# A change to a kernel

A Trainium2 kernel in Tile. Each change is traced through the code before it is run; then its result is given, and at the end why.

## The inputs

From the reference program:

~~~python
D_MODEL = 1024
BATCH = 1
SEQ = 256
DEPTH = 1
GRID_W = 64
N_MEM = 256
EPS = 1e-6
ATT_HEADS = 8
ATT_KV_HEADS = 2
ATT_HEAD_DIM = 64
ATT_WIDTH = ATT_HEADS * ATT_HEAD_DIM
KV_WIDTH = ATT_KV_HEADS * ATT_HEAD_DIM
ROPE_THETA = 10000.0
Q_BLOCK = 128
SGU_GROUPS = 4
SGU_WIDTH = 512
SGU_GROUP_CH = SGU_WIDTH // SGU_GROUPS
SGU_CHUNK = 128
IN_COLS = ATT_WIDTH + 2 * KV_WIDTH + 2 * SGU_WIDTH + 2 * D_MODEL
X_HEADS = 4
X_HEAD_DIM = 128
X_WIDTH = X_HEADS * X_HEAD_DIM
N_GROUPS = 4
EXPERTS_PER_GROUP = 4
N_EXPERTS = N_GROUPS * EXPERTS_PER_GROUP
TOP_K = 2
D_EXPERT = 512
DEPTH_2 = 2
N_MIXERS = 4
HEADS_PER_GROUP = 4
GROUP_WIDTH = D_MODEL // N_MIXERS
HD = GROUP_WIDTH // HEADS_PER_GROUP
MIX_WIDTH = N_MIXERS * GROUP_WIDTH
NSA_HEADS = HEADS_PER_GROUP
NSA_CMP_LEN = 32
NSA_CMP_STRIDE = 16
NSA_CMP_HIDDEN = 4 * HD
NSA_SEL_LEN = 64
NSA_TOPK = 16
NSA_WINDOW = 512
DIFF_HEADS = HEADS_PER_GROUP
DIFF_QK_DIM = HD // 2
DIFF_V_DIM = HD
GLA_HEADS = HEADS_PER_GROUP
HG_DK = HD
def setup_inputs(seed=0):
    out = dict(first_inputs(seed))
    for name, value in second_inputs(seed + 1).items():
        if name != "x":
            out[name + "_2"] = value
    return out
def setup_inputs(seed=0):
    import zlib
    import numpy as np
    out = dict(_drawn_inputs(seed))
    spreads = {}
    factors = {'nsa_qk_gain_2': 3.591,
     'diff_qk_gain_2': 3.562,
     'gla_norm_2': 2.947,
     'hgrn_norm_2': 3.634,
     'ple_norm_2': 19.249,
     'diff_lambda_2': 2.776,
     'diff_norm_2': 4.055}
    for name, (base, spread) in spreads.items():
        noise = np.random.default_rng([zlib.crc32(name.encode()), seed]).standard_normal(out[name].shape)
        drawn = base * np.exp(spread * noise) if base else spread * noise
        out[name] = __import__('jax').numpy.asarray(drawn.astype(out[name].dtype))
    for name, factor in factors.items():
        out[name] = (out[name] * factor).astype(out[name].dtype)
    return out
~~~

## The kernel

This version passes the check below. Parts that the changes do not touch are left out, as marked.

~~~python
import math
from contextlib import ExitStack, contextmanager
from functools import partial
from types import SimpleNamespace
import numpy as np
import concourse.bass as bass
import concourse.tile as tile
from concourse import mybir
from concourse._compat import with_exitstack
F32 = mybir.dt.float32
F32R = mybir.dt.float32r
BF16 = mybir.dt.bfloat16
# ... lines 13 to 19 left out
D = 1024
# ... lines 21 to 44 left out
        same = (r[:, None] // (2 * lv)) == (r[None, :] // (2 * lv))
# ... lines 46 to 93 left out
def _layout(i):
# ... lines 95 to 117 left out
    gu = np.stack([i["w_gate"][0], i["w_up"][0]], 1).reshape(16, 2, 2, 4, 128, 512)
# ... lines 119 to 146 left out
    gu = np.stack([i["moe_w_gate_2"][0], i["moe_w_up_2"][0]], 1).reshape(8, 2, 2, 4, 128, 7, 512)
# ... lines 148 to 161 left out
    def tile(self, shape, dt, name, tag=None, **k):
        return (self.first if (tag or name) in self.early else self.rest).tile(shape, dt, name=name, tag=tag or name, **k)
class _Prog:
    def __init__(self, ctx, tc, io, dump):
        self.tc, self.nc, self.io, self.dump_to = tc, tc.nc, io, dump
# ... lines 167 to 175 left out
        self.sp = None
        pairs = [pool(f"ps{n}", 2, space=PSUM) for n in range(3)]
        ones = [pool(f"ps{n}", 1, space=PSUM) for n in (3, 4)]
        self.psA = _Banks(pairs[0], pairs[1])
        self.psB = _Banks(pairs[2])
# ... lines 181 to 188 left out
        self.ss_n, self.gates = 0, []
        self.side = []
        self.late, self.last_split = [], None
        self.first_norm = False
        self.gcols = self.cp.tile([128, 10, 8], F32, name="gcols")
# ... lines 194 to 202 left out
    def phase(self, name, hl, raw=0, early=(), whole=False, **counts):
        self.counts = counts
        with ExitStack() as ctx:
            pool = lambda n, bufs: ctx.enter_context(self.tc.tile_pool(name=name + n, bufs=bufs))
            first, dead = self.raws, early and pool("_e", 2)
            if raw:
                self.raws = [pool("_r", raw)] * raw + first
            if whole:
                self.raws = self.raws + self.hls
            if hl:
                self.hl = self.hls + [pool("_w", hl)] * hl
            self.sp = _Tiles(early, dead, pool("", 2))
            self.turn_of = self.turn_hl = 0
            yield
            self.raws, self.hl = first, self.hls
        self.sp = None
# ... lines 219 to 224 left out
    def t8(self, name, dt=F32):
        return self.sp.tile([128, 2048], dt, name=name, tag="t8", bufs=self.counts["t8"])
# ... lines 227 to 229 left out
        return self.sp.tile(shape, dt, name=name, tag=tag, bufs=self.counts[tag])
    def bank(self, pool, name):
        return pool.take(name)
# ... lines 233 to 254 left out
    def load_ahead(self, *aps):
        for ap in aps:
            w = self.base.tile([128, 2048], F32, name="raw")
            self.nc.sync.dma_start(w[:, :ap.shape[1]], ap)
            self.ahead.append(w)
# ... lines 260 to 276 left out
        tiles = [self.split(w[:, i * n:(i + 1) * n]) for i in range(2)]
        self.run_late()
        def at(k, c0=0, c1=cols):
# ... lines 280 to 282 left out
    def later(self, chunks, do):
        self.late.append([chunks, do])
    def run_late(self, whole=False):
        due, self.late = self.late, []
        for n, do in due:
            if whole or n <= 1:
                for ins in do():
                    self.behind((ins,), (self.last_split[0 if ins.ins.engine == mybir.EngineType.Activation else 1],))
            else:
                self.late.append([n - 1, do])
    def behind(self, ins, last):
        for i, to in zip(ins, last):
            if not to:
                continue
            self.tc.add_manual_dep(i.ins, to.ins.name, mybir.DependencyInfo(
                mybir.DependencyClass.NoSync, mybir.DependencyReason.DATA), reason="issue order")
# ... lines 299 to 303 left out
    def warm(self, n):
        ps = self.bank(self.psC, "ps_w")
        for _ in range(n):
            ins = self.nc.tensor.matmul(ps, self.still, self.still[:, None, :].to_broadcast([128, 4, 128]), start=True, stop=True)
            self.behind((ins,), (self.mm_ins,))
# ... lines 309 to 314 left out
    def rsqrt(self, dst, src, mul, add, n, pool=False):
# ... lines 316 to 331 left out
    def squares(self, c, n, ts=(0, 1)):
        w = D // n
        for t in ts:
            ins = self.nc.scalar.activation(self.junk[:, :w], self.x[:, t, c * w:(c + 1) * w], AF.Square,
                                            accum_out=self.ss[:, t, c:c + 1])
        self.ss_n = n
        return ins
    def scaled(self, x, ss):
        rs = self.sp.tile([128, 2], F32, name="rs")
        self.rsqrt(rs, ss, 1.0 / D, EPS, 2)
        return self.scale_by(x, rs)
    def scale_by(self, x, rs):
        nc = self.nc
        xs = self.t8("xs").rearrange("p (t d) -> p t d", t=2)
        for c in range(2):
            sl = slice(c * 512, (c + 1) * 512)
# ... lines 348 to 357 left out
    def rms_x(self):
        return self.scaled(self.x, self.sum_x())
    def rstd_x(self):
        rs = self.sp.tile([128, 2], F32, name="rs")
        self.rsqrt(rs, self.sum_x(), 1.0 / D, EPS, 2)
        return rs
# ... lines 364 to 368 left out
    def split_evac(self, hi, lo, src, scale=None):
# ... lines 370 to 372 left out
        return (nc.scalar.activation(hi, src, AF.Identity, scale=scale),
                nc.vector.scalar_tensor_tensor(lo, src, scale, hi.bitcast(F32), op0=ALU.mult, op1=ALU.subtract))
    def transposed(self, xs, gain, pool=None, tag="t8"):
        nc = self.nc
        hi, lo = (self.tn(tag, "xt" + n, [128, 8, 256], F32R) for n in "hl")
        pool = pool or self.psA
        for k2 in range(4):
            ps = self.bank(pool, "ps_tr").rearrange("p (k t) -> p k t", k=2)
            for k in range(2):
                for t in range(2):
                    nc.tensor.transpose(ps[:, k, t * 128:(t + 1) * 128],
                                        xs[:, t, (2 * k2 + k) * 128:(2 * k2 + k + 1) * 128], self.ident)
            for k in range(2):
                kk = 2 * k2 + k
                ins = self.split_evac(hi[:, kk], lo[:, kk], ps[:, k], gain[:, kk:kk + 1])
        self.gates, self.tr_ins = [()] * 2 + [ins] * 8, ins
        return hi, lo
    def part_out(self, w, ps, xt, k0, n, g, first, last):
# ... lines 391 to 395 left out
        if last:
            xs = self.x[:, :, g * 256:(g + 1) * 256]
# ... lines 398 to 400 left out
        ps = self.bank(pool, name).rearrange("p (c t) -> p c t", c=2)
# ... lines 402 to 416 left out
        ps = self.turned(lambda c, t: pr[:, t, c * 128:(c + 1) * 128], "ps_p", self.psS)
# ... lines 418 to 420 left out
    def mixer1(self):
        nc, io = self.nc, self.io
# ... lines 423 to 501 left out
        def rotate():
            qk = v.qk
            ssq = self.sp.tile([128, 2, 10], F32, name="ssq")
            for t in range(2):
                sq = self.sp.tile([128, 10, 64], F32, name="sq", bufs=1)
# ... lines 507 to 512 left out
            for t in range(2):
                sq = self.sp.tile([128, 10, 64], F32, name="sq", bufs=1)
# ... lines 515 to 536 left out
        def head(h):
# ... lines 538 to 548 left out
            for k in range(2):
                for i, a in enumerate((v.p_t, p_t)):
                    sl = slice(64 * i, 64 * i + 64)
                    nc.tensor.matmul(o[sl], v.v[:, k, sl], a[:, k], start=k == 0, stop=k == 1)
            self.split_evac(v.ot[0][:, p], v.ot[1][:, p], o)
        def unit_mix(g2):
# ... lines 555 to 568 left out
            sl = slice(2 * g2, 2 * g2 + 2)
# ... lines 570 to 576 left out
        def merge(mm):
# ... lines 578 to 586 left out
            nc.vector.scalar_tensor_tensor(tmp, v.gates[g][:, m], 1.0, ps, op0=ALU.add, op1=ALU.mult)
            nc.vector.tensor_tensor(tmp[:, 0], tmp[:, 0], tmp[:, 1], op=ALU.add)
            nc.scalar.activation(v.mg[0][:, mm], tmp[:, 0], AF.Copy, scale=0.5)
            nc.vector.scalar_tensor_tensor(v.mg[1][:, mm], tmp[:, 0], 0.5, v.mg[0][:, mm].bitcast(F32),
                                           op0=ALU.mult, op1=ALU.subtract)
        def out(g, i):
            if i == 0:
# ... lines 594 to 596 left out
                v.out.append((w, self.bank(self.psA, "ps_r").rearrange("p (t c) -> p t c", t=2)))
            w, ps = v.out[g]
            self.part_out(self.split(w[:, i * 1024:(i + 1) * 1024]), ps, v.mg, 4 * i, 4, g, i == 0, i == 1)
        def cross_norm():
            self.warm(16)
            v.xt = self.transposed(self.rms_x(), self.gcols[:, 1])
        def cross_q(g):
# ... lines 604 to 606 left out
            nc.scalar.mul(v.q_t[:, 2 * g:2 * g + 2], cols_of(v.xt, io["w_cq"][g], "ps_cq"), 128 ** -0.5)
# ... lines 608 to 616 left out
        def cross_out(i):
            if i == 0:
                v.wc = [self.load(io["w_co"][g].rearrange("p k c -> p (k c)")) for g in range(2)]
                v.pc = [[self.bank(self.psA, "ps_co") for t in range(2)] for g in range(2)]
            for g in range(2):
                w = self.split(v.wc[g][:, i * 1024:(i + 1) * 1024])
                for t in range(2):
# ... lines 624 to 626 left out
                    if i == 1:
                        xs = self.x[:, t, g * 512:(g + 1) * 512]
                        nc.vector.tensor_tensor(xs, xs, v.pc[g][t], op=ALU.add)
                        self.squares(g, 2, (t,))
        steps = dict(mn=mem_norm, xn=norm, ln=unit_norm, tb=tables, ro=rotate, tq=turn_qk, cn=cross_norm)
# ... lines 632 to 642 left out
    def load_consts(self):
        nc, io = self.nc, self.io
        o, w = _COFF["ident"]
        nc.sync.dma_start(self.ident, io["consts"][:, o:o + w])
        nc.sync.dma_start(self.gcols, io["gcols"].rearrange("p (n k) -> p n k", k=8))
    def load_x(self):
        nc, io = self.nc, self.io
# ... lines 650 to 655 left out
    def logits(self, gain, wr, n, xt):
        nc = self.nc
        xt = xt.rearrange("p (k t) -> p k t", k=8)
        lg = self.bank(self.psB, "ps_lg")[:, :2 * n].rearrange("p (t n) -> p t n", t=2)
        for k2 in range(4):
            ps = self.turned(lambda c, t: self.x[:, t, (2 * k2 + c) * 128:(2 * k2 + c + 1) * 128], "ps_tr", self.psA)
            self.xt_ins = (
                nc.scalar.activation(xt[:, 2 * k2], ps[:, 0], AF.Identity, scale=gain[:, 2 * k2:2 * k2 + 1]),
                nc.vector.tensor_scalar(xt[:, 2 * k2 + 1], ps[:, 1], gain[:, 2 * k2 + 1:2 * k2 + 2], None, op0=ALU.mult))
            for k in (2 * k2, 2 * k2 + 1):
                for t in range(2):
                    nc.tensor.matmul(lg[:, t], xt[:, k, t * 128:(t + 1) * 128], wr[:, k], start=k + t == 0, stop=k + t == 8)
# ... lines 668 to 670 left out
    def fill(self, n=1):
        for _ in range(n):
            if self.side:
                self.side.pop(0)()
# ... lines 675 to 707 left out
        ps = self.bank(self.psC, "ps_rk")[:, :2 * n].rearrange("p (t n) -> p t n", t=2)
        before = self.c("before").bitcast(BF16)
# ... lines 710 to 715 left out
    def split_rows(self, rs):
        nc = self.nc
        h = self.sp.tile([128, 2, D], F32R, name="xsh", bufs=1)
        l = self.sp.tile([128, 2, D], F32R, name="xsl", bufs=1)
        for t in range(2):
            for c in range(2):
                sl = slice(c * 512, (c + 1) * 512)
                hi = nc.scalar.activation(h[:, t, sl], self.x[:, t, sl], AF.Copy, scale=rs[:, t:t + 1])
                if t + c == 0:
                    self.behind((hi,), self.xt_ins)
        def low(t, c, last=None):
            sl = slice(c * 512, (c + 1) * 512)
            ins = nc.vector.scalar_tensor_tensor(l[:, t, sl], self.x[:, t, sl], rs[:, t:t + 1], h[:, t, sl].bitcast(F32),
                                                 op0=ALU.mult, op1=ALU.subtract)
            self.behind((ins,), (last,))
            return ins
        return (h, l), low, hi
    def gate_splits(self, rows, low, ev):
        self.last_ev = ev[7]
        self.gates = [(rows, low), (rows, ev[0][1]), (rows, ev[2][1]), (ev[1][0], ev[4][1]), (ev[4][0], ev[6][1]), ev[7]]
    def tokens_of(self, mask, n):
        ps = self.bank(self.psC, "ps_ct")[:, :n]
        for t in range(2):
            self.nc.tensor.matmul(ps, self.c("before").bitcast(BF16)[:, 128:], mask[:, t], start=t == 0, stop=t == 1)
        return ps
    def overflow_flag(self, cnt, rows):
        nc = self.nc
        m = self.small("cnt", 1)
        nc.vector.tensor_reduce(m, cnt, axis=AX.X, op=ALU.max)
# ... lines 745 to 751 stand in the diff
        some = nc.values_load(flag[0:1, 0:1])
        raws, self.raws, ahead, self.ahead = self.raws, [r for r in self.raws if r not in (self.base, self.hls[0])], self.ahead, []
        with tc.If(some > 0):
            idr = self.sp.tile([128, 128], F32R, name="idr", bufs=1)
            nc.vector.tensor_copy(idr, self.ident)
            xt = self.t8("xo").rearrange("p (k t) -> p k t", k=8)
            for k in range(8):
                ps = self.bank(self.psC, "ps_xo")[:, :256]
                for t in range(2):
                    for h in range(2):
                        nc.tensor.matmul(ps[:, t * 128:(t + 1) * 128], parts[h][:, t, k * 128:(k + 1) * 128], idr,
                                         start=h == 0, stop=h == 1)
                nc.scalar.activation(xt[:, k], ps, AF.Identity, scale=gain[:, k:k + 1])
# ... lines 765 to 767 left out
            with tc.For_i(0, n, 1) as e:
                oc = self.sp.tile([128, 2], F32, name="oc")
                nc.sync.dma_start(oc, ov[bass.ds(e, 1)].rearrange("o p t -> (o p) t"))
                y = [self.bank(self.psA, "ps_oy") for _ in range(4)]
                for f in range(nf):
                    acc = []
                    for a, pool in ((0, self.psB), (1, self.psC)):
                        self.turn_of = 0
                        w = [self.load(gu(e, f, a, c)).rearrange("p (k c) -> p k c", k=4) for c in range(2)]
                        pss = [self.bank(pool, "ps_og").rearrange("p (m t) -> p m t", m=2) for _ in range(2)]
                        for m in range(4):
                            for k in range(8):
                                nc.tensor.matmul(pss[m // 2][:, m % 2], w[k // 4][:, k % 4, m * 128:(m + 1) * 128], xt[:, k],
                                                 start=k == 0, stop=k == 7)
                        acc.append(pss)
                    ht = self.t8("hto")[:, :1024].rearrange("p (k t) -> p k t", k=4)
                    for m in range(2):
                        sl = slice(2 * m, 2 * m + 2)
                        nc.scalar.activation(ht[:, sl], acc[0][m], AF.Silu)
                        nc.vector.tensor_tensor(ht[:, sl], ht[:, sl], acc[1][m], op=ALU.mult)
                    for c in range(2):
                        w = self.load(down(e, f, c))
                        for q, k, h, r in self.down_parts(w, nf, c):
                            for t in range(2):
                                nc.tensor.matmul(y[2 * t + h], ht[:, k, t * 128:(t + 1) * 128], r,
                                                 start=f == 0 and k == 0, stop=f == nf - 1 and k == 3)
                for t in range(2):
# ... lines 795 to 801 stand in the diff
        for q in range(4):
            part = w[:, q * 512:(q + 1) * 512]
            yield (q, q, c, part) if nf == 1 else (q, 2 * c + q // 2, q % 2, part)
    def moe1(self):
        nc, io = self.nc, self.io
        gain = self.gcols[:, 3]
        rs = self.rstd_x()
        self.once = [self.t8("x_t")]
        ps = self.logits(gain, self.w_r[0], 20, self.once[0])
        lg = self.small("lg", 2, 20)
        for t in range(2):
            nc.vector.scalar_tensor_tensor(lg[:, t], ps[:, t], rs[:, t:t + 1], self.b_r, op0=ALU.mult, op1=ALU.add)
        parts, low, rows = self.split_rows(rs)
# ... lines 815 to 822 left out
        for t in range(2):
            ins = nc.vector.scalar_tensor_tensor(groups(mask)[:, t], r[:, t, 1:], 1.5, selb[:, t], op0=ALU.is_lt, op1=ALU.mult)
# ... lines 825 to 833 left out
        comb = self.small("comb", 2, 16)
        nc.vector.tensor_tensor(groups(comb), w4[:, :, None, :].to_broadcast(sh), groups(mask), op=ALU.mult)
        self.dump("comb", comb)
        y = [self.bank(self.psA, "ps_y") for _ in range(4)]
        st = {}
        def places(g):
            oh = self.sp.tile([128, 2, 4, 64], F32R, name="oh")
            for t in range(2):
                nc.vector.tensor_tensor(oh[:, t], self.c("slots")[:, None, :64].to_broadcast([128, 4, 64]),
                                        rk[:, t, 4 * g:4 * g + 4, None].to_broadcast([128, 4, 64]), op=ALU.is_equal)
            st["oh", g] = oh
            st["xe", g] = self.t8("xe").rearrange("p (k e s) -> p k e s", k=8, e=4)
        def gather(g, k):
            oh, xe = st["oh", g], st["xe", g]
            ps = self.bank(self.psC if g else self.psG, "ps_ga")[:, :256].rearrange("p (e s) -> p e s", e=4)
            for n, (t, h) in enumerate((t, h) for t in range(2) for h in range(2)):
                nc.tensor.matmul(ps, parts[h][:, t, k * 128:(k + 1) * 128], oh[:, t], start=n == 0, stop=n == 3)
            if k % 2:
                nc.vector.tensor_scalar(xe[:, k], ps, gain[:, k:k + 1], None, op0=ALU.mult)
            else:
                nc.scalar.activation(xe[:, k], ps, AF.Identity, scale=gain[:, k:k + 1])
        def turn(j):
            oh = st["oh", j // 2][:, :, 2 * (j % 2):2 * (j % 2) + 2].rearrange("p t e s -> p t (e s)").bitcast(F32)
            ps = self.bank(self.psC, "ps_oh")
            for t in range(2):
                nc.tensor.transpose(ps[:, t * 128:(t + 1) * 128], oh[:, t], self.ident)
            for t in range(2):
                nc.tensor.matmul(ps[:, 256:258], oh[:, t], comb[:, t, 2 * j:2 * j + 2], start=t == 0, stop=t == 1)
            oht = self.sp.tile([128, 256], F32R, name="oht", bufs=3)
            cw = self.sp.tile([128, 1], F32, name="cw", bufs=3)
            nc.scalar.copy(oht, ps[:, :256])
            for b in range(2):
                r = slice(64 * b, 64 * b + 64)
                nc.scalar.copy(cw[r], ps[r, 256 + b:257 + b])
            st["oht", j] = oht, cw
        def products(ps, xs, aps, first=True, last=True):
            ws = [self.load_halves(ap) for ap in aps]
            for k in range(4):
                for b in range(2):
                    nc.tensor.matmul(ps[64 * b:64 * b + 64], xs(k, b), ws[b][k // 2][:, k % 2 * 512:(k % 2 + 1) * 512],
                                     start=first and k == 0, stop=last and k == 3)
        def up(j, a):
            xe = st["xe", j // 2]
            ps = self.bank(self.psB, "ps_gu")
            for c in range(2):
                products(ps, lambda k, b: xe[:, 4 * c + k, 2 * (j % 2) + b], [io["w_gu1"][2 * j + b, a, c] for b in range(2)],
                         c == 0, c == 1)
                self.fill(2)
# ... lines 882 to 886 left out
        def hidden(j):
# ... lines 888 to 891 left out
            nc.scalar.copy(ht.rearrange("p f s -> p (f s)"), pt)
            st["ht", j] = ht
        def down(j):
            ht = st["ht", j]
            for c in range(2):
                ps = self.bank(self.psC, "ps_d")
                products(ps, lambda k, b: ht[:, k, 64 * b:64 * b + 64], [io["w_d1"][2 * j + b, c] for b in range(2)])
                o = [self.sp.tile([128, 512], F32R, name="oe" + n) for n in "hl"]
# ... lines 900 to 911 left out
        flag = self.overflow_flag(self.tokens_of(mask, 16), 64)
        def second(j):
            up(j, 1)
            self.side.append(partial(turn, j))
            if j == 7:
                self.fill(99)
            if j < 6 and j % 2 == 0:
                places(j // 2 + 1)
                self.side += [partial(gather, j // 2 + 1, k) for k in range(8)]
        def first(j):
            if j % 2 == 0:
                self.fill(99)
            up(j, 0)
        parts_of = {"u": first, "v": second, "h": hidden, "d": down, "s": scatter}
# ... lines 926 to 929 left out
        for t in range(2):
            for c in range(2):
                xs = self.x[:, t, c * 512:(c + 1) * 512]
                nc.vector.tensor_tensor(xs, xs, y[2 * t + c], op=ALU.add)
                self.squares(c, 2, (t,))
        w = io["w_in2_0"].rearrange("g p k c -> g p (k c)")
        self.load_ahead(io["g_final"].broadcast_to([128, D]), w[3], w[4], w[5])
        self.overflow(flag, parts, gain, comb, (rk, 64 - 1000.5), 16, 1,
                      lambda e, f, a, c: io["w_gu1"][bass.ds(e, 1), a, c].rearrange("o p k c -> (o p) (k c)"),
                      lambda e, f, c: io["w_d1"][bass.ds(e, 1), c].rearrange("o p k c -> (o p) (k c)"))
        self.dump("x3", self.x)
    def norm2(self, l, gain):
        nc = self.nc
        if not self.first_norm:
            self.warm(16)
            return self.transposed(self.rms_x(), gain)
        self.first_norm, x = False, self.x
        self.warm(16)
        g = self.load(self.io["g_final"].broadcast_to([128, D]), D)
        ss = self.sum_x()
        rs, rq = (self.sp.tile([128, 2], F32, name="rs") for _ in range(2))
        self.rsqrt(rs, ss, 1.0 / D, EPS, 2)
        for c in range(2):
            for t in range(2):
                sl = slice(c * 512, (c + 1) * 512)
                nc.vector.tensor_tensor(x[:, t, sl], x[:, t, sl], g[:, sl], op=ALU.mult)
                nc.scalar.activation(self.junk[:, :512], x[:, t, sl], AF.Square, accum_out=self.ss[:, t, c:c + 1])
        su = self.sp.tile([128, 2], F32, name="ss")
        nc.vector.tensor_reduce(su, self.ss[:, :, :2], axis=AX.X, op=ALU.add)
        nc.vector.tensor_tensor(rq, rs, rs, op=ALU.mult)
        nc.vector.tensor_tensor(su, su, rq, op=ALU.mult)
        self.rsqrt(rq, su, 1.0 / D, EPS, 2)
        nc.vector.tensor_tensor(rq, rq, rs, op=ALU.mult)
        xs = self.scale_by(x, rq)
        xt = self.transposed(xs, gain)
        for c in range(2):
            for t in range(2):
                sl = slice(c * 512, (c + 1) * 512)
                nc.gpsimd.tensor_scalar(x[:, t, sl], x[:, t, sl], rs[:, t:t + 1], None, op0=ALU.mult)
        return xt
    def head_rstd(self, name, x, d, pool=True):
# ... lines 971 to 973 left out
        for t in range(2):
            sq = self.sp.tile([128, 512], F32, name="hsq", tag="pr", bufs=3)
# ... lines 976 to 980 left out
    def mixer2(self, l):
        nc, io = self.nc, self.io
# ... lines 983 to 995 left out
        xt = self.norm2(l, self.gcols[:, 4 + 3 * l])
# ... lines 997 to 1089 left out
        def gates():
# ... lines 1091 to 1191 left out
        def to_mix(c2):
# ... lines 1193 to 1200 left out
            sl = slice(2 * c2, 2 * c2 + 2)
            self.split_evac(v.mix[0][:, sl], v.mix[1][:, sl], ps)
        def out(g, m):
# ... lines 1204 to 1207 left out
            w, bank, parts, n = v.out[g]
# ... lines 1209 to 1227 left out
    def linear_attention(self, qt, kt, b):
        nc = self.nc
        at = self.sp.tile([128, 8, 3, 128], F32, name="at", tag="at", bufs=1)
        zs, xk = [], []
        for _ in range(2):
# ... lines 1233 to 1240 left out
        def fill_z(z, e, lv, first=False):
            sl = slice(0, lv) if first else slice(lv, 2 * lv)
# ... lines 1243 to 1325 left out
    def compressed(self, l, k2, pos, cw2, gc, q_t, ng, out):
        nc, io = self.nc, self.io
        ps = self.bank(self.psD, "ps_ch").rearrange("p (j c) -> p j c", j=2)
# ... lines 1329 to 1341 left out
        nc.scalar.copy(hid, ps)
        hv = self.sp.tile([128, 2, 4, 32], F32, name="hv", bufs=1)
        self.zero(hv)
        yield
        ps = self.bank(self.psD, "ps_cht")[:, :128].rearrange("p (j c n) -> p j c n", j=2, c=2)
# ... lines 1347 to 1350 left out
        th = self.sp.tile([128, 2, 2, 15], F32, name="hth", bufs=1)
        nc.scalar.activation(th, ps[:, :, :, :15], AF.Tanh, scale=0.5)
        nc.vector.scalar_tensor_tensor(hk, th[:, 0], 1.0, ps[:, 0, :, :15], op0=ALU.add, op1=ALU.mult)
        for c in range(2):
            sh = [128, 4, 15]
            nc.vector.scalar_tensor_tensor(hv[:, c, :, :15], th[:, 1, c, None].to_broadcast(sh), 1.0,
                                           ps[:, 1, c, None, :15].to_broadcast(sh), op0=ALU.add, op1=ALU.mult)
        ps = self.bank(self.psD, "ps_cc")
# ... lines 1359 to 1364 left out
        for h in range(4):
            nc.scalar.copy(vc[32 * h:32 * h + 32, h], ps[32 * h:32 * h + 32, 64:128])
# ... lines 1367 to 1374 left out
        yield
        ps = self.bank(self.psD, "ps_kct")
        nc.tensor.transpose(ps[:, :15], kc.rearrange("p a d -> p (a d)"), self.ident[:15, :15])
        for a in range(2):
            r = slice(64 * a, 64 * a + 64)
            nc.scalar.activation(kct[r, a, :15], ps[r, :15], AF.Identity, scale=gc[r, 3:4])
# ... lines 1381 to 1383 left out
        ps = self.bank(self.psD, "ps_cs")[:, :128].rearrange("p (t h n) -> p t h n", t=2, h=4)
# ... lines 1385 to 1401 left out
        yield
        ps = self.bank(self.psD, "ps_pc")
# ... lines 1404 to 1406 left out
        nc.scalar.copy(pct, ps[:, :256])
        ps = self.bank(self.psD, "ps_co").rearrange("p (c t) -> p c t", c=2)
        for c in range(2):
            nc.tensor.matmul(ps[:, c], vc[:, 2 * c:2 * c + 2].rearrange("p h d -> p (h d)"), pct, start=True, stop=True)
        nc.vector.tensor_tensor(out, out, ps, op=ALU.add)
        yield
# ... lines 1413 to 1420 left out
    def sparse_head(self, q_t, k_t, ng, h):
# ... lines 1422 to 1444 left out
        for br in range(2):
# ... lines 1446 to 1448 left out
            nc.scalar.copy(pts[:, br], ps[:, :3])
        return pts
    def diff_head(self, l, q_t, k_t, lam):
# ... lines 1452 to 1457 left out
        self.behind((nc.vector.tensor_tensor(lm, l4[:, :, 0], l4[:, :, 1], op=ALU.mult),), self.tr_ins[1:])
# ... lines 1459 to 1462 left out
        def head(h):
# ... lines 1464 to 1466 left out
            for c in range(2):
# ... lines 1468 to 1476 left out
                for t in range(2):
                    sl = slice(t * 128, t * 128 + 128 * (t + 1))
                    m = mx[:, 2 * c + t:2 * c + t + 1]
                    nc.vector.tensor_reduce(m, sc[:, sl], axis=AX.X, op=ALU.max, negate=True)
                    nc.scalar.activation(pr[:, sl], sc[:, sl], AF.Exp, bias=m, accum_out=sm[:, 2 * c + t:2 * c + t + 1])
# ... lines 1482 to 1484 left out
            pts = self.sp.tile([128, 2, 3, 128], F32, name="dpt", tag="pt", bufs=3)
            for c in range(2):
                p = prs[c]
                nc.scalar.mul(p[:, :128], p[:, :128], sm[:, 2 * c:2 * c + 1])
                nc.vector.tensor_scalar(p[:, 128:], p[:, 128:], sm[:, 2 * c + 1:2 * c + 2], None, op0=ALU.mult)
                ps = self.bank(self.psS, "ps_dp").rearrange("p (n t) -> p n t", n=4)
                for n in range(3):
                    nc.tensor.transpose(ps[:, n], p[:, n * 128:(n + 1) * 128], self.ident)
# ... lines 1493 to 1528 stand in the diff
            else:
                nc.sync.dma_start(self.out[:, :, sl], self.x[:, :, sl])
        self.dump(f"h{l}c", self.x)
# ... lines 1532 to 1538 stand in the diff
            wg = self.weights(io["w_fg"][j], 8)
            wu = self.weights(io["w_fu"][j], 8)
            hh = self.sp.tile([128, 2, 256], F32R, name="ffh")
            hl = self.sp.tile([128, 2, 256], F32R, name="ffl")
            for m in range(2):
                ps = self.bank(self.psB, "ps_fg").rearrange("p (a t) -> p a t", a=2)
                self.proj_t(ps[:, 0], wg, m, xt, 8)
                self.proj_t(ps[:, 1], wu, m, xt, 8)
                sg = self.sp.tile([128, 256], F32, name="ffs")
                nc.scalar.activation(sg, ps[:, 0], AF.Silu)
                nc.vector.tensor_tensor(sg, sg, ps[:, 1], op=ALU.mult)
                nc.scalar.copy(hh[:, m], sg)
# ... lines 1551 to 1565 stand in the diff
        nc, io = self.nc, self.io
        gain = self.gcols[:, 8]
        rs = self.rstd_x()
        self.once = [self.t8("once"), self.t8("x_t")]
        ps = self.logits(gain, self.w_r[1], 8, self.once[1])
        lg = self.small("lg", 2, 8)
        nc.vector.tensor_tensor(lg, ps, rs[:, :, None].to_broadcast([128, 2, 8]), op=ALU.mult)
        parts, low, rows = self.split_rows(rs)
# ... lines 1574 to 1576 left out
        st = {}
# ... lines 1578 to 1587 left out
        last = nc.vector.tensor_copy(idx, wide)
        def in_order(name, a):
            o = self.small(name, 2, 8)
            for t in range(2):
                ins = nc.vector.tensor_tensor(tmp[:, t], hot, a[:, t, None, :].to_broadcast(sh), op=ALU.mult)
                self.behind((ins,), (last,))
# ... lines 1594 to 1596 left out
        low(1, 0, last)
        rk_o = in_order("rk_o", rk)
        def weigh():
            st["comb"] = comb = self.top2(lg, 8, mask)
            st["comb_o"] = in_order("comb_o", comb)
            nc.vector.tensor_scalar(wide, pos, 4.5, 64.0, op0=ALU.is_lt, op1=ALU.mult)
            past = self.small("past", 2, 8)
            nc.vector.tensor_tensor(past, rk, wide[:, None, :].to_broadcast([128, 2, 8]), op=ALU.subtract)
            nc.vector.tensor_tensor(wide, cnt, wide, op=ALU.subtract)
            st["past"] = past
            st["flag"] = self.overflow_flag(wide, 64)
        _, expert = nc.values_load_multi_w_load_instructions(idx[0:1, :], engines=(mybir.EngineType.SP,), min_val=0, max_val=7)
        def of(name, p, *i):
            return io[name][(bass.ds(expert[p], 1), *i)].rearrange("o p k c -> (o p) k c")
        groups = dict(a=(0, 2, 128), n=(5, 3, 64), b=(2, 2, 128), c=(4, 1, 128))
        def places(g):
            p, n, w = groups[g]
            oh = self.sp.tile([128, 2, n, w], F32R, name="oh", tag="oh", bufs=1)
            ins = nc.vector.tensor_tensor(oh, self.c("slots")[:, None, None, :w].to_broadcast([128, 2, n, w]),
                                          rk_o[:, :, p:p + n, None].to_broadcast([128, 2, n, w]), op=ALU.is_equal)
            st["oh", g] = oh
            if g == "n":
                st["xn"] = self.sp.tile([128, 8, 3, 64], F32, name="xn", bufs=1)
                return ins
            for i in range(n):
                xe = self.t8("xe", F32R)
                st["xe", p + i] = [xe[:, h * 1024:(h + 1) * 1024].rearrange("p (k s) -> p k s", k=8) for h in range(2)]
            return ins
        def gather(g, k):
            p, n, w = groups[g]
            oh = st["oh", g].rearrange("p t e s -> p t (e s)")
            first = g in "an"
            ps = self.bank(self.psG if first else self.psC, "ps_ga")[:, :n * w]
            for i, (t, h) in enumerate((t, h) for t in range(2) for h in range(2)):
                ins = nc.tensor.matmul(ps, parts[h][:, t, k * 128:(k + 1) * 128], oh[:, t], start=i == 0, stop=i == 3)
                if not first:
                    self.behind((ins,), (self.mm_ins,))
            def empty():
                if g == "n":
                    return nc.scalar.activation(st["xn"][:, k].rearrange("p e s -> p (e s)"), ps, AF.Identity, scale=gain[:, k:k + 1]),
                ins = ()
                for i in range(n):
                    xe = st["xe", p + i]
                    ins += self.split_evac(xe[0][:, k], xe[1][:, k], ps[:, i * 128:(i + 1) * 128], gain[:, k:k + 1])
                return ins
            if first:
                return empty()
            self.later(1, empty)
        def turn(p):
            n = 1 if p < 5 else 2
            oh = self.sp.tile([128, 2, n, 128 // n], F32, name="oh1", bufs=1)
            w = 128 // n
            nc.vector.tensor_tensor(oh, self.c("slots")[:, None, None, :w].to_broadcast([128, 2, n, w]),
                                    rk_o[:, :, p, None, None].to_broadcast([128, 2, n, w]), op=ALU.is_equal)
            ps = self.bank(self.psC, "ps_oh")
            for t in range(2):
                nc.tensor.transpose(ps[:, t * 128:(t + 1) * 128], oh[:, t].rearrange("p n s -> p (n s)"), self.ident)
            if n == 1:
                st["oht", p] = oht = self.sp.tile([128, 256], F32R, name="oht", bufs=1)
                nc.scalar.copy(oht, ps[:, :256])
                return
            for b in range(2):
                r = slice(64 * b, 64 * b + 64)
                nc.scalar.copy(ohn[r, b], ps[r, :256])
        def products(out, xs, ws, first, last):
            for k, (x, w) in enumerate(zip(xs, ws)):
                for b in range(2):
                    ins = nc.tensor.matmul(out[64 * b:64 * b + 64], x, w[b], start=first and k == 0, stop=last and k + 1 == len(xs))
                    self.behind((ins,), (self.mm_ins,))
                    self.mm_ins = ins
        def narrow(m):
            both = range(2)
            if m > 0:
# ... lines 1670 to 1672 left out
                for c in both:
                    w = self.load(of("w_d2", 5 + j, f, c).rearrange("p k c -> p (k c)"))
# ... lines 1675 to 1679 left out
            if m < 21:
                j, f = divmod(m, 7)
                if f == 2:
                    self.side.append(partial(turn, 5 + j))
                ps = self.bank(self.psD, "ps_gn")
                for c in both:
                    w = [self.load(of("w_gu2", 5 + j, f, a, c).rearrange("p k c -> p (k c)")) for a in both]
                    products(ps, [st["xn"][:, 4 * c + k, j] for k in range(4)],
                             [[w[b][:, k * 512:(k + 1) * 512] for b in both] for k in range(4)], c == 0, c == 1)
                hn = self.sp.tile([128, 512], F32, name="hn", bufs=1)
                self.later(ahead, lambda: (nc.scalar.copy(hn, ps),))
                turns.append(partial(turn_hn, hn))
        def turn_hn(hn):
            ps = turned(hn).rearrange("p (k b s) -> p k b s", k=4, b=2)
            htn = st["htn"] = self.sp.tile([128, 4, 64], F32, name="htn", bufs=1)
            self.later(ahead - 1, lambda: (nc.scalar.activation(htn, ps[:, :, 0], AF.Silu),
                                           nc.vector.tensor_tensor(htn, htn, ps[:, :, 1], op=ALU.mult)))
        def turned(h):
            ps = self.bank(self.psC, "ps_ht")
            for k in range(4):
                ins = nc.tensor.transpose(ps[:, k * 128:(k + 1) * 128], h[:, k * 128:(k + 1) * 128], self.ident)
                self.behind((ins,), (self.mm_ins,))
            return ps
        def up(n):
# ... lines 1704 to 1706 left out
            for a in range(2):
                for c in range(2):
# ... lines 1709 to 1717 left out
                    else:
                        self.fill()
                if a == 0:
                    self.later(ahead - 1, lambda ps=ps: (nc.scalar.activation(h, ps, AF.Silu),))
                else:
                    self.later(ahead - 1, lambda ps=ps: (nc.vector.tensor_tensor(h, h, ps, op=ALU.mult),))
            st["h", n] = h
        def turn_h(n):
# ... lines 1726 to 1729 left out
            self.later(ahead - 1, lambda: self.split_evac(*(t.rearrange("p k s -> p (k s)") for t in ht), ps))
            st["ht", n] = ht
        def down(n):
            p, f = divmod(n, 7)
            if f == 0:
                st["yd", p] = [self.bank(self.psB, "ps_yd") for _ in range(2)]
            yd, ht = st["yd", p], st["ht", n]
            for c in range(2):
                w = self.weights(of("w_d2", p, f, c), 2)
# ... lines 1739 to 1742 left out
                if c == 0:
                    self.fill()
            if f == 6:
                finish(p, yd)
        def finish(p, yd):
            st["o", p] = []
            def empty(y):
                o = [self.sp.tile([128, 512], F32R, name="oe" + i, tag="oe", bufs=3) for i in "hl"]
                st["o", p].append(o)
                return self.split_evac(o[0], o[1], y)
            for c, y in enumerate(yd):
                self.later(1 + c, partial(empty, y))
            self.side += [partial(scatter, p, c, t) for c in range(2) for t in range(2)]
        def scatter(p, c, t):
            ps = self.bank(self.psC, "ps_sc")
            if len(st["o", p]) <= (c if p < 5 else 0):
                self.run_late(True)
            oht, o = (st["oht", p], st["o", p][c]) if p < 5 else (ohn[:, c], st["o", p][0])
            for i in range(2):
                ins = nc.tensor.matmul(ps, oht[:, t * 128:(t + 1) * 128], o[i], start=i == 0, stop=i == 1)
                self.behind((ins,), (self.mm_ins,))
# ... lines 1764 to 1773 stand in the diff
        ev = [gather("a", k) for k in range(8)]
        places("n")
        evn = [gather("n", k) for k in range(8)]
        self.gates = [(evn[7][0], ev[7][3])]
        ohn = self.sp.tile([128, 2, 256], F32R, name="ohn", bufs=1)
        nc.gpsimd.memset(ohn.bitcast(F32), 0.0)
        at = {(1, 2): "b", (3, 2): "c"}
        for n in range(36):
            if n < 35:
# ... lines 1783 to 1785 left out
                if f == 4:
                    self.side.append(partial(turn, p))
                if (p, f) in at:
                    self.fill(99)
                    g = at[p, f]
                    places(g)
                    self.side += [partial(gather, g, k) for k in range(8)]
                up(n)
            else:
# ... lines 1795 to 1814 stand in the diff
    p.out = out
    def block1():
        with p.phase("mix1", 1, **MIX1):
            p.mixer1()
        with p.phase("moe1", 0, raw=6, whole=True, t8=3):
            p.moe1()
    def layer0():
        with p.phase("mix2_0", 0, **MIX2):
            p.first_norm = not start
            p.mixer2(0)
        with p.phase("ffn", 4, t8=3):
            p.ple(0, p.ffn())
    def layer1():
# ... lines 1828 to 1836 stand in the diff
    for f in (block1, layer0, layer1):
        if not start or f.__name__ == start:
            f()
    if start and start != "layer1":
        p.nc.sync.dma_start(out, p.x)
def kernel(**inputs):
    import concourse.bacc as _bacc
    import concourse.tile as _tile
    from concourse.bass_utils import run_bass_kernel_spmd as _run
    nc = _bacc.Bacc("TRN2", target_bir_lowering=False, num_devices=1)
    arrays, io = {}, {}
    for name, a in _layout({k: np.asarray(v) for k, v in inputs.items()}).items():
        arrays[f"in_{name}"] = a
        io[name] = nc.dram_tensor(f"in_{name}", a.shape, mybir.dt.from_np(a.dtype), kind="ExternalInput").ap()
    out = nc.dram_tensor("out_0", (128, 2, D), F32, kind="ExternalOutput").ap()
# ... lines 1852 to 1854 left out
    return r.results[0]["out_0"].transpose(1, 0, 2).reshape(1, S, D)
~~~

## The check

Each version is built for the chip and then run in the instruction-level simulator with its race detector on. The run must end, and the outputs must be finite and agree with the reference within bounds. A version can fail by a data race, a semaphore race, a deadlock, NaN or inf, wrong values, a read of memory that it has not written, or a refusal by the build. The simulator fills memory that was never written with NaN and refuses most reads of bytes that still belong to an earlier tile. Tile gives a tile its slot at its first write; tiles of one tag take their slots in the order in which the code first writes them, while other ready work may be reordered; a deadlock over slots is found when the kernel is built.

## Change 1, to the kernel above

~~~diff
--- before.py
+++ after.py
@@ -745,7 +745,7 @@
         f = self.sp.tile([128, 1], I32, name="flag", bufs=1)
         nc.vector.tensor_scalar(f, m, rows + 0.5, None, op0=ALU.is_gt)
         return f
-    def overflow(self, flag, parts, gain, comb, past, n, nf, gu, down):
+    def overflow(self, flag, parts, gain, comb, past, n, nf, gu, down, squares=True):
         nc, tc = self.nc, self.tc
         over = self.small("over", 2, n)
         nc.vector.scalar_tensor_tensor(over, past[0], past[1], comb, op0=ALU.is_gt, op1=ALU.mult)
@@ -795,7 +795,7 @@
                     for c in range(2):
                         xo = self.x[:, t, c * 512:(c + 1) * 512]
                         nc.vector.scalar_tensor_tensor(xo, y[2 * t + c], oc[:, t:t + 1], xo, op0=ALU.mult, op1=ALU.add)
-            for c in range(2):
+            for c in range(2 * squares):
                 self.squares(c, 2)
         self.raws, self.ahead = raws, ahead
     def down_parts(self, w, nf, c):
@@ -1493,36 +1493,40 @@
                 nc.scalar.copy(pts[:, c], ps[:, :3])
             return pts
         return head
-    def ple_rows(self, l):
+    def ple_rows(self, l, pp, pool):
         nc, io = self.nc, self.io
         p = self.load(io[f"p_t_{l}"].rearrange("p k t -> p (k t)"), 512)
         p = [a.rearrange("p (k t) -> p k t", k=2) for a in self.split(p[:, :512])]
-        pp = self.sp.tile([128, 2, D], F32, name="pp", bufs=1)
         w = self.weights(io[f"w_pp_{l}"], 2)
         for t in range(2):
             for c in range(2):
-                ps = self.bank(self.psB, "ps_pp")
+                ps = self.bank(pool, "ps_pp")
                 for k in range(2):
                     self.mm3(ps, [a[:, k, t * 128:(t + 1) * 128] for a in p],
                              w(k, c * 512, (c + 1) * 512), k == 0, k == 1)
-                nc.scalar.copy(pp[:, t, c * 512:(c + 1) * 512], ps)
-        return pp
-    def ple(self, l, pp=None):
+                nc.scalar.copy(pp[t][c], ps)
+            yield
+    def ple(self, l, pp):
         nc, io = self.nc, self.io
         if l == 0:
-            self.warm(16)
-        xs = self.rms_x()
-        pp = pp or self.ple_rows(l)
-        xt = self.transposed(xs, self.gcols[:, 6 + 3 * l])
+            self.warm(6)
+        xt = self.transposed(self.x, self.gcols[:, 6 + 3 * l])
+        for c in range(2):
+            self.behind((self.squares(c, 2),), self.tr_ins)
+        rs = self.rstd_x()
+        nc.vector.tensor_scalar(rs, rs, 0.5, None, op0=ALU.mult)
         for g in range(4):
             w = self.weights(io[f"w_ple_{l}"][g], 8)
             ps = self.bank(self.psA, "ps_pl").rearrange("p (t c) -> p t c", t=2)
             for t in range(2):
                 self.proj(ps[:, t], w, xt, t, 8)
             sl = slice(g * 256, (g + 1) * 256)
-            th = self.sp.tile([128, 2, 256], F32, name="ple_th")
-            nc.scalar.activation(th, ps, AF.Tanh, scale=0.5)
-            nc.vector.scalar_tensor_tensor(th, th, 1.0, pp[:, :, sl], op0=ALU.add, op1=ALU.mult)
+            th = self.sp.tile([128, 2, 256], F32, name="ple_th", tag="oe" if l else "ple_th", bufs=3 if l else 2)
+            for t in range(2):
+                nc.scalar.activation(th[:, t], ps[:, t], AF.Tanh, scale=rs[:, t:t + 1])
+            for t in range(2):
+                nc.vector.scalar_tensor_tensor(th[:, t], th[:, t], 1.0, pp[t][g // 2][:, g % 2 * 256:(g % 2 + 1) * 256],
+                                               op0=ALU.add, op1=ALU.mult)
             nc.vector.scalar_tensor_tensor(self.x[:, :, sl], th, 0.5, self.x[:, :, sl], op0=ALU.mult, op1=ALU.add)
             if l == 0:
                 self.squares(g, 4)
@@ -1532,7 +1536,10 @@
     def ffn(self):
         nc, io = self.nc, self.io
         xs = self.rms_x()
-        pp = self.ple_rows(0)
+        pp = self.sp.tile([128, 2, 2, 512], F32, name="pp", bufs=1)
+        pp = [[pp[:, t, c] for c in range(2)] for t in range(2)]
+        for _ in self.ple_rows(0, pp, self.psB):
+            pass
         xt = self.transposed(xs, self.gcols[:, 5])
         y = [self.bank(self.psA, "ps_fy") for _ in range(4)]
         for j in range(14):
@@ -1551,15 +1558,14 @@
                 nc.vector.tensor_tensor(hl[:, m], sg, hh[:, m].bitcast(F32), op=ALU.subtract)
             wd = self.weights(io["w_fd"][j], 2)
             for k in range(2):
-                for t in range(2):
-                    for c in range(2):
+                for c in range(2):
+                    for t in range(2):
                         self.mm3(y[2 * t + c], [a[:, k, t * 128:(t + 1) * 128] for a in (hh, hl)],
                                  wd(k, c * 512, (c + 1) * 512), j + k == 0, j == 13 and k == 1)
-        for t in range(2):
-            for c in range(2):
+        for c in range(2):
+            for t in range(2):
                 xs = self.x[:, t, c * 512:(c + 1) * 512]
                 nc.vector.tensor_tensor(xs, xs, y[2 * t + c], op=ALU.add)
-                self.squares(c, 2, (t,))
         self.dump("h0b", self.x)
         return pp
     def moe2(self):
@@ -1764,10 +1770,7 @@
                 self.mm_ins = ins
             xo = self.x[:, t, c * 512:(c + 1) * 512]
             empty = lambda: (nc.vector.scalar_tensor_tensor(xo, ps, st["comb_o"][:, t, p:p + 1], xo, op0=ALU.mult, op1=ALU.add),)
-            if p == 4:
-                st["last"] = *empty(), self.squares(c, 2, (t,))
-            else:
-                self.later(1, empty)
+            self.later(1, empty)
         turns, ahead = [], len(self.hl) // 2
         steps = {int(1 + 1.55 * m): m for m in range(22)}
         low(1, 1, places("a"))
@@ -1795,20 +1798,25 @@
                 self.run_late(True)
                 turn_h(n - 1)
                 self.run_late(True)
+                pa = self.sp.tile([128, 3, 512], F32, name="ppa", tag="xn", bufs=1)
+                pp = [[pa[:, 0], pa[:, 1]], [pa[:, 2], self.sp.tile([128, 512], F32, name="ppb", tag="oh", bufs=1)]]
+                more = self.ple_rows(1, pp, self.psA)
+                next(more)
             if n > 0:
                 down(n - 1)
             if n in steps:
                 narrow(steps[n])
         self.run_late(True)
-        self.fill(99)
-        add, sq = st["last"]
-        self.gates = [(), (sq, add), (sq, add)]
-        flat = lambda a: a.rearrange("p k c -> p (k c)")
-        self.load_ahead(flat(io["p_t_1"]), flat(io["w_pp_1"]), flat(io["w_ple_1"][0]), flat(io["w_ple_1"][1]))
+        next(more)
+        while self.side or self.late:
+            self.fill()
+            self.run_late(True)
+        self.load_ahead(*(io["w_ple_1"][g].rearrange("p k c -> p (k c)") for g in range(4)))
         self.overflow(st["flag"], parts, gain, st["comb"], (st["past"], 64 - 1000.5), 8, 7,
                       lambda e, f, a, c: io["w_gu2"][bass.ds(e, 1), f, a, c].rearrange("o p k c -> (o p) (k c)"),
-                      lambda e, f, c: io["w_d2"][bass.ds(e, 1), f, c].rearrange("o p k c -> (o p) (k c)"))
+                      lambda e, f, c: io["w_d2"][bass.ds(e, 1), f, c].rearrange("o p k c -> (o p) (k c)"), False)
         self.dump("h1b", self.x)
+        return pp
 @with_exitstack
 def tile_two_blocks(ctx, tc, io, out, dump=None, start=None):
     p = _Prog(ctx, tc, io, dump)
@@ -1828,9 +1836,7 @@
         with p.phase("mix2_1", 0, **MIX2):
             p.mixer2(1)
         with p.phase("moe2", 2, raw=4, t8=4):
-            p.moe2()
-        with p.phase("ple1", 2, t8=3):
-            p.ple(1)
+            p.ple(1, p.moe2())
     if start and start != "block1":
         p.load_consts()
         p.load_x()
~~~

### Trace

1. Hunks in order.
- `overflow` gains `squares=True`; its closing loop becomes `range(2 * squares)`, touching `self.ss`, `self.ss_n`.
- `ple_rows` becomes a generator taking `pp` and `pool`; one `yield` per `t`.
- `ple` transposes `self.x` directly, squares afterwards, halves `rs`, uses it as the Tanh scale; `th` takes tag "oe" (bufs 3) for `l == 1`.
- `ffn` allocates `pp` as [128,2,2,512], drains the generator on `psB`, swaps the `t`/`c` loops, drops `squares`.
- `scatter`: `p == 4` is now deferred like the rest; its `squares` goes.
- `moe2` at `n == 35`: tiles `ppa` (tag "xn") and `ppb` (tag "oh"), generator on `psA`; new drain loop; `load_ahead` of four `w_ple_1` chunks; `overflow(..., False)`; returns `pp`.
- `layer1`: phase "ple1" goes, `ple(1, ...)` runs inside phase "moe2".

2. Generator count. `for t in range(2)` yields twice. `moe2` calls `next(more)` once at `n == 35` and once after the loop: t=0, then t=1, no StopIteration. `ffn` exhausts it. All four `pp[t][c]` get their `nc.scalar.copy`.

3. Arithmetic of `ple`. Old: tanh(0.5 · ((x·rs)·gain @ W)). New: `ps[:, t]` holds (x·gain @ W) with tokens on partitions, and `rs[:, t:t + 1]` holds 0.5·rstd per token, so the argument is identical. `self.x` is indexed `[:, t, cols]` like `xs`. A `[128,1]` fp32 SBUF scale on an activation reading PSUM is an operand form the Trainium skill's "ScalarE: Activation LUTs" allows. Column index: g=0 → `pp[t][0][:, 0:256]`, g=1 → `pp[t][0][:, 256:512]`, g=2 → `pp[t][1][:, 0:256]`, g=3 → `pp[t][1][:, 256:512]`, equal to the old `g * 256` slice. `xt` and `rs` are taken before `x` is updated in the g loop.

4. Who writes `ss` after the removed `squares`? After `ffn`, the next reader is `rstd_x` in `ple(0)`, preceded by `squares(0, 2)` and `squares(1, 2)`, which write `ss[:, t, 0:2]` and set `ss_n = 2`. After `moe2` the same pair runs in `ple(1)`, after the overflow block, so `range(0)` inside the `If` loses nothing. `moe1` keeps the default, `range(2)`. The `behind` edges point from later squares back to `tr_ins`, an earlier pair, and form no cycle.

5. `ffn` accumulation. Each `y[2 * t + c]` is its own bank; `start` is `j + k == 0`, `stop` at j=13, k=1, unchanged by the loop swap. `pp` is still 8192 B, bufs 1.

6. Tag "xn", bufs 1: can `ppa` get the slot? `ppa` is first written by the copy at `n == 35` and needs every reader of `st["xn"]` finished. `steps` keys are int(1 + 1.55 m): m=0 → 1, m=10 → 16, m=20 → 32, m=21 → 33. `xn` is read only under `if m < 21`, last at n=32. All readers precede `ppa` in the code and none depends on it. Sizes: 8·3·64·4 = 6144 B against 3·512·4 = 6144 B, no growth.

7. Tag "oh", bufs 1: `ppb` waits for `st["oh", "c"]`. `places("c")` runs at (p, f) = (3, 2), n=23, and queues eight gathers on `side`; `up(28)` reads the `xe` they fill, so they are emitted before n=28. `turn` uses the separate tag "oh1". `ppb` is first written in the second `next`, long after. Sizes: the tag is 2·2·128·4 = 2048 B, `ppb` 512·4 = 2048 B. The overflow body as printed allocates neither "oh" nor "xn", so `pp` survives until `ple` reads it.

8. `psA` banks. Four "ps_pp" banks are each written by `mm3` and emptied at once by a copy. For t=0 both copies go to `pa`, free by step 6, so no bank is held against a later instruction. `down(34)` uses `psB`, scatters `psC`. The four "ps_oy" banks of the overflow follow once all four copies end. `_Banks.take` and the definitions of `psD` and `psG` are left out.

9. Weight tiles across the yield. `p` (one `split`, high and low) and `w` (`weights(..., 2)`, two splits per `tiles = [self.split(...) for i in range(2)]`) stay live until the second `next`. Between them `down(34)` calls `self.weights(..., 2)` twice, four more splits. If those four needed a slot held by `p` or `w`, whose last readers are the t=1 matmuls written later, is there a cycle? The t=1 matmuls need only `psA` banks, `p` and `w`; they carry no printed `behind` edge to `down(34)`, and their copies need `pa[:, 2]` and `ppb`. The scheduler may run them early and release the slots. The slot count is `self.hls + [pool("_w", 2)] * 2`, and `hls`, `split` and `mm3` are left out, so the total cannot be formed. No printed line makes the cycle.

10. Drain loop. `finish(4, yd)` at n=35 queues `later(1, empty y0)`, `later(2, empty y1)` and four scatters. The post-loop `run_late(True)` emits both empties, so `st["o", 4]` has two entries. Trip 1: scatter(4,0,0) emits matmuls into a `psC` bank and queues its add; `run_late(True)` emits the add. Trips 2 to 4 repeat this; both lists are then empty, so every add to `x` precedes the overflow and `ple`. Each bank is emptied before the next is taken.

11. Tag "oe", bufs 3, with four tiles for p=4: h0, l0, h1, l1. l1 needs the slot of h0, read by scatter(4,0,0) and (4,0,1), now written after the l1 write. Those two scatters depend on `oht`, h0, l0 and the `mm_ins` chain, not on l1. Their adds get a `behind` edge to `last_split`, not to the l1 write. The old code had the same `run_late(True)` before `fill(99)`; the p=4 adds get a new edge, and the last split does not wait for them. `th` for `l == 1` is 2·256·4 = 2048 B, the size of an "oe" tile, bufs 3 agrees, and its four writes follow all scatters, g=3 reusing the slot of g=0 after its add.

12. Tag "t8", four slots in "moe2". `ple(1)` needs two for `transposed`, none for `xs`. Earlier users (`once`, `xe`, `xo`, `hto`) have their last reads before it; what reads `self.once` is left out. Phase "moe2" gains at most a few `rs`/`ss` bytes.

13. Ahead queue. It now holds `w_ple_1[0..3]`; `overflow` saves and restores it, and `ple` consumes g=0..3 in that order with no load between. Four ahead tiles were live across the `If` before as well, so `self.base` sees no more pressure. The removed `self.gates` line carried NoSync ordering only; `transposed` resets it.

14. Forecast. No printed line gives a race, stale read or wrong value. The riskiest new access is the write of `ppa` into the single "xn" slot, closed by `if m < 21` with last step n=32. The residual risk is a slot deadlock at build from step 9. The version is expected to pass.

Verdict before the run: it passes the check (chance of passing: 66 in 100).

### Result

The version passed the check.

## Why change 1 passed

A near version deadlocked:

~~~text
DeadlockException: Deadlock detected!
Tile xo_17719 (needed by I-17716, BassTileConditionalBlock from kernel.py::754) is waiting for a slot of tag 't8' of pool 'moe2' (bufs=4); only 1 of that tag's slots is held (by pp_17582), but this control-flow block can't start until as many are free as its body uses.
If the tiles on a line above must be live at the same time, raise bufs= for their tag or give some of them another tag.
  line 1854, in kernel: with _tile.TileContext(nc, schedule_with_timeline_sim=True) as tc:
~~~

From that version to this one:

~~~diff
--- before.py
+++ after.py
@@ -1505,5 +1505,5 @@
                     self.mm3(ps, [a[:, k, t * 128:(t + 1) * 128] for a in p],
                              w(k, c * 512, (c + 1) * 512), k == 0, k == 1)
-                nc.scalar.copy(pp[:, t, c * 512:(c + 1) * 512], ps)
+                nc.scalar.copy(pp[t][c], ps)
             yield
     def ple(self, l, pp):
@@ -1525,5 +1525,7 @@
             for t in range(2):
                 nc.scalar.activation(th[:, t], ps[:, t], AF.Tanh, scale=rs[:, t:t + 1])
-            nc.vector.scalar_tensor_tensor(th, th, 1.0, pp[:, :, sl], op0=ALU.add, op1=ALU.mult)
+            for t in range(2):
+                nc.vector.scalar_tensor_tensor(th[:, t], th[:, t], 1.0, pp[t][g // 2][:, g % 2 * 256:(g % 2 + 1) * 256],
+                                               op0=ALU.add, op1=ALU.mult)
             nc.vector.scalar_tensor_tensor(self.x[:, :, sl], th, 0.5, self.x[:, :, sl], op0=ALU.mult, op1=ALU.add)
             if l == 0:
@@ -1535,5 +1537,6 @@
         nc, io = self.nc, self.io
         xs = self.rms_x()
-        pp = self.sp.tile([128, 2, D], F32, name="pp", bufs=1)
+        pp = self.sp.tile([128, 2, 2, 512], F32, name="pp", bufs=1)
+        pp = [[pp[:, t, c] for c in range(2)] for t in range(2)]
         for _ in self.ple_rows(0, pp, self.psB):
             pass
@@ -1796,5 +1799,6 @@
                 turn_h(n - 1)
                 self.run_late(True)
-                pp = self.t8("pp").rearrange("p (t c) -> p t c", t=2)
+                pa = self.sp.tile([128, 3, 512], F32, name="ppa", tag="xn", bufs=1)
+                pp = [[pa[:, 0], pa[:, 1]], [pa[:, 2], self.sp.tile([128, 512], F32, name="ppb", tag="oh", bufs=1)]]
                 more = self.ple_rows(1, pp, self.psA)
                 next(more)
~~~

The exposed place is `pp` of layer 1. It is written in `moe2` before `tc.If(some > 0)` in `overflow` and read in `ple(1)` after it, so it holds its slots across the block.

The deciding rule comes from the near version's message: a control-flow block cannot start "until as many are free as its body uses".

That version had `pp = self.t8("pp")`, holding one of four "t8" slots. The body takes `self.t8("xo")` and `self.t8("hto")` once per `f` with `nf` 7, eight tile calls on that tag. The message does not print the demand, but three free slots were too few, so it is likely all four. I-17716 waited for `pp_17582`, whose readers in `ple` come after the block, and the build found the deadlock.

This version uses `tag="xn"` for `ppa` and `tag="oh"` for `ppb`, and the printed body allocates neither tag. `ppa` is 3·512·4 = 6144 B, equal to 8·3·64·4. `ppb` is 512·4 = 2048 B, equal to 2·2·128·4. Their earlier occupants are last read before the new writes: `xn` under `if m < 21`, `oh` in `gather`.

The original kernel has the same block. It was safe because `pp` was made afterwards, in phase "ple1". A run on the chip: not run.

The trace in hindsight. Step 7 decided it: "allocates neither "oh" nor "xn"", though it argued survival of `pp`, not the block's entry demand. Step 12 checked "t8" only for `ple(1)` after the block, and step 14 ranked the "xn" write as riskiest instead of the hold across the `If`. The sizes 6144, 2048 and 8192 B and the keys 16, 32 and 33 recount correctly. The clean build settles the slot doubts of steps 8 and 9. These rested on left-out lines: step 4 (`sum_x`), 6 (rest of `narrow`), 7 (`up`, three body lines), 10 (contents of `side`), 12 (`once`) and 13 (use of `gates`).

To carry over. When a change makes a tile live across a `tc.If` block, list the tags that the block's body allocates and check that the tile's tag is not among them. If it is, and the tile is read only after the block by instructions that depend on the block, the remaining free slots must cover the body's demand, or the build deadlocks.
